# A change to a kernel

A Trainium2 kernel in Tile. Each change is traced through the code before it is run; then its result is given, and at the end why.

## The inputs

From the reference program:

~~~python
D_MODEL = 1024
BATCH = 1
SEQ = 2048
DEPTH = 1
D_SSM = D_MODEL // 2
SSM_GROUP = 16
N_SSM_GROUPS = D_SSM // SSM_GROUP
SSM_STATE = 64
DT_MIN = 0.001
DT_MAX = 0.1
D_CONV = D_MODEL // 2
CONV_WIDTH = 31
N_BRANCH = 2
SPLITS = [D_SSM, D_SSM + D_CONV, D_SSM + 2 * D_CONV, D_SSM + 2 * D_CONV + D_MODEL]
D_IN = D_SSM + 2 * D_CONV + N_BRANCH * D_MODEL
N_GROUPS = 4
N_EXP_PER_GROUP = 8
N_EXPERTS = N_GROUPS * N_EXP_PER_GROUP
TOP_K_INNER = 2
D_FF_EXPERT = D_MODEL // 4
ROW_BLOCK = 128
LN_EPS = 1e-5
ALPHA = (2.0 * DEPTH) ** 0.25
BETA = (8.0 * DEPTH) ** -0.25
kernel_name = "hybrid_s5_conformer_hmoe_deepnorm"
~~~

## The kernel

This version passes the check below. Parts that the changes do not touch are left out, as marked.

~~~python
import math
from contextlib import ExitStack
import concourse.bass as bass
import concourse.tile as tile
from concourse import mybir
from concourse.bass import ds
from concourse._compat import with_exitstack
from concourse.masks import make_identity
F32 = mybir.dt.float32
F32R = mybir.dt.float32r
BF16 = mybir.dt.bfloat16
I32 = mybir.dt.int32
U32 = mybir.dt.uint32
AF = mybir.ActivationFunctionType
OP = mybir.AluOpType
AX = mybir.AxisListType
ET = mybir.EngineType
PSUM = bass.MemoryType.PSUM
DRAM = bass.MemoryType.DRAM
S = 2048
D = 1024
NS = 4
NT = 16
NE = 32
FF = 256
ALPHA = 2.0 ** 0.25
EPS = 1e-5
CAP = 2048
JB = 4
MAGIC = 12582912.0
RSQ = float(0x5F3759DF)
def dap(ap, offset, dims):
    return bass.AP(tensor=ap.tensor, offset=ap.offset + offset, ap=[list(d) for d in dims])
class K:
    pass
def _free(ap):
    n = 1
    for d in ap.shape[1:]:
        n *= d
    return n
class Clocked:
    def __init__(self, eng, cost):
        self.eng, self.cost, self.t = eng, cost, 0.0
    def __getattr__(self, name):
        f = getattr(self.eng, name)
        def call(*args, **kw):
            self.t += self.cost(name, args, kw)
            return f(*args, **kw)
        return call
def dve_cost(name, args, kw):
    n = _free(args[0])
    fast = name in ("tensor_scalar", "tensor_copy", "memset")
    ap = 0.06 if any(not isinstance(v, (int, float)) and _free(v) == 1 for v in args[2:4] if hasattr(v, "shape")) else 0.0
    return 0.16 + ap + n * (0.53e-3 if fast else 1.045e-3)
def pe_cost(name, args, kw):
    if name == "transpose":
        return 0.107
    n = max(_free(args[2]), 64)
    return n / 2400.0 * (4 if args[2].dtype == F32 else 1)
@with_exitstack
def layer(ctx, tc, a, out, dbg=None, upto="all"):
    nc = tc.nc
    A, G, SP = nc.scalar, nc.gpsimd, nc.sync
    V, PE = Clocked(nc.vector, dve_cost), Clocked(nc.tensor, pe_cost)
    dr = ctx.enter_context(tc.tile_pool(name="dr", bufs=1, space=DRAM))
    def dram(name, shape, dt=F32):
        if dbg is not None and name in dbg:
            return dbg[name]
        return dr.tile(shape, dt, name=name)
    cst = ctx.enter_context(tc.tile_pool(name="cst", bufs=1))
    big = ctx.enter_context(tc.tile_pool(name="big", bufs=1))
    wp = ctx.enter_context(tc.tile_pool(name="wp", bufs=1))
    ps = ctx.enter_context(tc.tile_pool(name="ps", bufs=1, space=PSUM))
    NBIG = 9
    def bigt(shape, dt, name):
        n = 1
        for d in shape[1:]:
            n *= d
        return big.tile(shape, dt, name=name, tag="big", bufs=NBIG)
    def pmm(shape, name="mm"):
        return ps.tile(shape, F32, name=name, tag="mm", bufs=4)
    def paux(shape, name="aux"):
        return ps.tile(shape, F32, name=name, tag="aux", bufs=4)
    ident = cst.tile([128, 128], F32, name="ident")
    make_identity(nc, ident[:])
    ones = cst.tile([128, 128], F32, name="ones")
    V.memset(ones, 1.0)
    onesm = cst.tile([128, 128], F32, name="onesm")
# ... lines 89 to 92 left out
    def fill(lead=-4.0):
        n = 0
        while bg and V.t < PE.t + lead:
            k = n % min(len(bg), 2 if bg[0].__name__ == 's5_constants' else 1)
            v = next(bg[k], "end")
            if v == "end":
                bg.pop(k)
            elif v == "wait":
                V.t = max(V.t, PE.t + lead)
            n += 1
    def drain():
        while bg:
            for _ in bg[0]:
                pass
            bg.pop(0)
    BI, BG, BC, CB, LG, LB = 0, 28, 44, 52, 56, 60
    cols = cst.tile([128, 64], F32, name="cols")
    cw = cst.tile([128, 124], F32, name="cw")
    def split(hi, lo, src, src2=None):
        A.activation(hi, src, AF.Copy)
        V.tensor_tensor(lo, src, hi.bitcast(F32), op=OP.subtract)
    def rsqrt(pool, dst, var, shape, tag):
        v = pool.tile(shape, F32, name="rs_v", tag=tag + "v")
        t = pool.tile(shape, F32, name="rs_t", tag=tag + "t")
        V.tensor_scalar(v, var, EPS, None, op0=OP.add)
        V.tensor_scalar(dst.bitcast(I32), v.bitcast(I32), -0.5, RSQ, op0=OP.mult, op1=OP.add)
        for _ in range(3):
            V.tensor_tensor(t, dst, dst, op=OP.mult)
            V.tensor_tensor(t, t, v, op=OP.mult)
            V.tensor_scalar(t, t, -0.5, 1.5, op0=OP.mult, op1=OP.add)
            V.tensor_tensor(dst, dst, t, op=OP.mult)
    class Wt:
        pass
    def wload(parts, nk):
        w = Wt()
        w.nk = nk
        w.raw = wp.tile([128, nk, 128], F32, name="wraw", tag="raw", bufs=1, padded_shape=[128, 8, 128])
        for src, k0 in parts:
            n = src.shape[0] // 128
            SP.dma_start(w.raw[:, k0:k0 + n, :], src.rearrange("(k p) c -> p k c", p=128))
        return w
    def wsplit(w):
        w.hi = wp.tile([128, w.nk, 128], F32R, name="whi", tag="hi", bufs=2, padded_shape=[128, 8, 128])
        w.lo = wp.tile([128, w.nk, 128], F32R, name="wlo", tag="lo", bufs=2, padded_shape=[128, 8, 128])
        split(w.hi, w.lo, w.raw)
    def mm3(p, wh, wl, xh, xl, first, last):
        PE.matmul(p, wh, xh, start=first, stop=False)
        PE.matmul(p, wh, xl, start=False, stop=False)
        PE.matmul(p, wl, xh, start=False, stop=last)
# ... lines 142 to 151 left out
    hd = dram("hd", [S, D])
    pctx = ExitStack()
    ev = pctx.enter_context(tc.tile_pool(name="ev", bufs=1, side="right"))
    p0 = ExitStack()
    P0 = p0.enter_context(tc.tile_pool(name="p0", bufs=1, side="right"))
    px = ExitStack()
    PX = px.enter_context(tc.tile_pool(name="px", bufs=1, side="right"))
    XH = [bigt([128, 8, 512], F32R, f"xh{s}") for s in range(NS)]
    XL = [bigt([128, 8, 512], F32R, f"xl{s}") for s in range(NS)]
    def win(m):
        return wload([(w_in[:, m * 128:(m + 1) * 128], 0)], 8)
    XT = {}
    def xfetch(i):
        XT[i] = PX.tile([128, D], F32, name="xt", bufs=3)
        SP.dma_start(XT[i], x[i * 128:(i + 1) * 128, :])
    def xturn(i, b):
        s, q = divmod(i, 4)
        xt = XT[i]
        pt = paux([128, 4, 128])
        for k in range(4):
            PE.transpose(pt[:, k, :], xt[:, (4 * b + k) * 128:(4 * b + k + 1) * 128], ident)
        hi = XH[s][:, 4 * b:4 * b + 4, q * 128:(q + 1) * 128]
        A.activation(hi, pt, AF.Copy)
        V.tensor_tensor(XL[s][:, 4 * b:4 * b + 4, q * 128:(q + 1) * 128], pt, hi.bitcast(F32), op=OP.subtract)
    def proj(w, s, between=None):
        p = pmm([128, 512])
        for k in range(8):
            if between is not None:
                between(k)
            mm3(p, w.hi[:, k, :], w.lo[:, k, :], XH[s][:, k, :], XL[s][:, k, :], k == 0, k == 7)
        return p
    xfetch(0)
    TILES = [8, 4, 9, 5, 10, 6, 11, 7, 0, 1, 2, 3] + list(range(12, 28))
    WQ = [win(TILES[0])]
    xfetch(1)
    xfetch(2)
    va = PX.tile([64, 128], F32, name="va")
    for r0, nm, n in ((BI, "b_in", 28), (BG, "b_glu", 16), (BC, "b_cout", 8), (CB, "conv_b", 4),
                      (LG, "ln_c_g", 4), (LB, "ln_c_b", 4)):
        SP.dma_start(va[r0:r0 + n, :], a[nm][0].rearrange("(r c) -> r c", c=128))
    vb = PX.tile([124, 128], F32, name="vb")
# ... lines 193 to 206 left out
    slot = [0]
    def later(k, f):
        late.append((slot[0] + k, f))
    def due():
        for e in [e for e in late if e[0] <= slot[0]]:
            late.remove(e)
            e[1]()
# ... lines 214 to 228 left out
    SG = {}
    def cb_evac(j):
        def f(s, p):
            SG[s] = ev.tile([128, 512], F32, name="sg", tag="ev", bufs=4)
            A.activation(SG[s], p, AF.Sigmoid, bias=cols[:, BI + 8 + j:BI + 9 + j])
        return f
    def ca_evac(j):
        def f(s, p):
            vt = SG.pop(s)
            V.scalar_tensor_tensor(vt, p, cols[:, BI + 4 + j:BI + 5 + j], vt, op0=OP.add, op1=OP.mult)
            G.dma_start(vd[j][:, 512 * s:512 * s + 512], vt)
        return f
    sp = pctx.enter_context(tc.tile_pool(name="sp", bufs=1))
    PWr = sp.tile([128, 16, 17], F32, name="PWr")
    PWi = sp.tile([128, 16, 17], F32, name="PWi")
    CTr = sp.tile([128, 16, 16], F32, name="CTr")
    CTi = sp.tile([128, 16, 16], F32, name="CTi")
    BB = sp.tile([128, 16, 2, 16], F32, name="BB")
    rho = sp.tile([128, 16], F32, name="rho")
    dsk = sp.tile([32, 16], F32, name="dsk")
    dmask = sp.tile([32, 16], F32, name="dmask")
    BD = [sp.tile([128, 2, 32], F32, name=f"BD{i}") for i in range(2)]
    def s5_constants():
        n = [0]
        def tmp(shape=None, dt=F32):
            n[0] += 1
            return P0.tile(shape or [128, 16], dt, name=f"t{n[0]}")
        lt = P0.tile([16, 2, 128], F32, name="lt")
        SP.dma_start(lt[:, 0, :], a["lam_re"][0].rearrange("(i t) p -> i (t p)", t=2))
        SP.dma_start(lt[:, 1, :], a["lam_im"][0].rearrange("(i t) p -> i (t p)", t=2))
        ld = P0.tile([16, 2], F32, name="ld")
        SP.dma_start(ld, a["log_dt"][0].rearrange("(i t) -> i t", t=2))
        lx = P0.tile([16, 2, 64], F32, name="lx")
# ... lines 262 to 266 left out
        l3 = P0.tile([128, 3, 16], F32, name="l3")
# ... lines 268 to 272 left out
        for ri, CT in ((0, CTr), (1, CTi)):
            nm = ("ssm_c_re", "ssm_c_im")[ri]
            for h in range(2):
                cl = P0.tile([128, 2, 64], F32, name="cl", bufs=2)
# ... lines 277 to 282 left out
        def vexp(dst, src):
            xc, kf, r, p, e = tmp(), tmp(), tmp(), tmp(), tmp(dt=I32)
            V.tensor_scalar(xc, src, -87.0, 88.0, op0=OP.max, op1=OP.min)
            V.tensor_scalar(kf, xc, 1.4426950408889634, MAGIC, op0=OP.mult, op1=OP.add)
            V.tensor_scalar(kf, kf, MAGIC, None, op0=OP.subtract)
            V.scalar_tensor_tensor(r, kf, -0.693359375, xc, op0=OP.mult, op1=OP.add)
            V.scalar_tensor_tensor(r, kf, 2.12194440e-4, r, op0=OP.mult, op1=OP.add)
            V.tensor_scalar(p, r, 1.0 / 5040.0, None, op0=OP.mult)
            for c in (1.0 / 720.0, 1.0 / 120.0, 1.0 / 24.0, 1.0 / 6.0, 0.5, 1.0):
                V.scalar_tensor_tensor(p, p, c, r, op0=OP.add, op1=OP.mult)
            V.tensor_scalar(e, kf, 127.0, 8388608.0, op0=OP.add, op1=OP.mult)
            V.scalar_tensor_tensor(dst, p, 1.0, e.bitcast(F32), op0=OP.add, op1=OP.mult)
# ... lines 295 to 298 left out
        V.tensor_tensor(t1, lr, dt, op=OP.mult)
        yield
        vexp(mag, t1)
        V.tensor_tensor(th, li, dt, op=OP.mult)
        yield
        kf, r, z, sn, cs = tmp(), tmp(), tmp(), tmp(), tmp()
        V.tensor_scalar(kf, th, 0.6366197723675814, MAGIC, op0=OP.mult, op1=OP.add)
        V.tensor_scalar(kf, kf, MAGIC, None, op0=OP.subtract)
# ... lines 307 to 309 left out
        V.tensor_tensor(z, r, r, op=OP.mult)
# ... lines 311 to 313 left out
        V.scalar_tensor_tensor(sn, sn, 1.0, r, op0=OP.add, op1=OP.mult)
# ... lines 315 to 318 left out
        V.tensor_scalar(cs, cs, 1.0, None, op0=OP.add)
        yield
        q, qa, qb = tmp(), tmp(), tmp()
        V.tensor_scalar(q, kf, 0.25, MAGIC, op0=OP.mult, op1=OP.add)
        V.tensor_scalar(q, q, MAGIC, None, op0=OP.subtract)
        V.scalar_tensor_tensor(q, q, -4.0, kf, op0=OP.mult, op1=OP.add)
        V.tensor_tensor(t1, q, q, op=OP.mult)
        V.tensor_scalar(t2, t1, 1.0, None, op0=OP.is_equal)
        V.tensor_tensor(qb, q, t2, op=OP.mult)
        V.tensor_scalar(qa, t1, -0.5, 1.0, op0=OP.mult, op1=OP.add)
        V.tensor_scalar(t2, t2, -1.0, 1.0, op0=OP.mult, op1=OP.add)
        V.tensor_tensor(qa, qa, t2, op=OP.mult)
        yield
        us, uc = tmp(), tmp()
        V.tensor_tensor(t1, qa, sn, op=OP.mult)
        V.tensor_tensor(t2, qb, cs, op=OP.mult)
        V.tensor_tensor(us, t1, t2, op=OP.add)
        V.tensor_tensor(t1, qa, cs, op=OP.mult)
        V.tensor_tensor(t2, qb, sn, op=OP.mult)
        V.tensor_tensor(uc, t1, t2, op=OP.subtract)
# ... lines 339 to 341 left out
        V.tensor_tensor(ar, mag, uc, op=OP.mult)
        V.tensor_tensor(ai, mag, us, op=OP.mult)
        yield
        am, fr, fi, den = tmp(), tmp(), tmp(), tmp()
        V.tensor_tensor(t1, lr, lr, op=OP.mult)
        V.tensor_tensor(den, li, li, op=OP.mult)
        V.tensor_tensor(den, den, t1, op=OP.add)
# ... lines 349 to 351 left out
        V.tensor_tensor(t1, am, lr, op=OP.mult)
        V.tensor_tensor(t2, ai, li, op=OP.mult)
        V.tensor_tensor(fr, t1, t2, op=OP.add)
        V.tensor_tensor(fr, fr, den, op=OP.mult)
        V.tensor_tensor(t1, ai, lr, op=OP.mult)
        V.tensor_tensor(t2, am, li, op=OP.mult)
        V.tensor_tensor(fi, t1, t2, op=OP.subtract)
        V.tensor_tensor(fi, fi, den, op=OP.mult)
        bl = P0.tile([128, 2, 16, 16], F32, name="bl")
        for ri, nm in ((0, "ssm_b_re"), (1, "ssm_b_im")):
# ... lines 362 to 364 left out
        def cmul(orr, oi, xr_, xi_, yr_, yi_, q1, q2):
            V.tensor_tensor(q1, xr_, yr_, op=OP.mult)
            V.tensor_tensor(q2, xi_, yi_, op=OP.mult)
            V.tensor_tensor(orr, q1, q2, op=OP.subtract)
            V.tensor_tensor(q1, xr_, yi_, op=OP.mult)
            V.tensor_tensor(q2, xi_, yr_, op=OP.mult)
            V.tensor_tensor(oi, q1, q2, op=OP.add)
        def bc(t, k):
            return t.unsqueeze(2).to_broadcast([128, 16, k])
# ... lines 374 to 381 left out
        V.tensor_tensor(rho, mag, mag, op=OP.mult)
        for _ in range(3):
# ... lines 384 to 391 left out
        zrow = PX.tile([32, 256], F32, name="zrow")
# ... lines 393 to 395 left out
        RT = p0.enter_context(tc.tile_pool(name="prt", bufs=1, side="right")).tile([128, 16, 2, 128], F32, name="RT")
# ... lines 397 to 431 left out
    CV = []
    bg.append(s5_constants())
    def xnext(s, k):
        i = 4 * (s + 1) + k // 2
        if i < NT:
            if k % 2 == 0 and i == 4:
                xfetch(4)
                xfetch(5)
            if k % 2 == 0 and i + 2 < NT:
                xfetch(i + 2)
            xturn(i, k % 2)
# ... lines 443 to 451 left out
    up = up_.enter_context(tc.tile_pool(name="up", bufs=1, side="right"))
    def u_evac(j):
        UT = up.tile([128, 16, 128], F32, name="ut", bufs=2)
        def f(s, p):
            o = UT[:, :, 32 * s:32 * s + 32].rearrange("p l c -> p c l")[:, :, ::-1]
            A.activation(o, p.rearrange("p (c l) -> p c l", l=16), AF.Identity, bias=cols[:, BI + j:BI + j + 1])
            if s == 3:
                for g in range(8):
                    A.dma_start(dap(ud[j], g * 32768, [[128, 16], [2048, 16], [1, 128]]), UT[16 * g:16 * g + 16])
        return f
# ... lines 462 to 464 left out
    ss = pctx.enter_context(tc.tile_pool(name="ss", bufs=1, side="right"))
    ST = {}
    def s5_a(i):
        st = ST[i] = K()
        CA = ss.tile([128, 2, 17, 16], F32, name="CA", bufs=2)
        st.CA = CA
        q1 = ss.tile([128, 17, 16], F32, name="q1")
        q2 = ss.tile([128, 17, 16], F32, name="q2")
# ... lines 473 to 476 left out
        V.tensor_tensor(q1, pr, cr, op=OP.mult)
        V.tensor_tensor(q2, pi, ci, op=OP.mult)
        V.tensor_tensor(CA[:, 0], q1, q2, op=OP.subtract)
        V.tensor_tensor(q1, pr, ci, op=OP.mult)
        V.tensor_tensor(q2, pi, cr, op=OP.mult)
        V.scalar_tensor_tensor(CA[:, 1], q1, -1.0, q2, op0=OP.mult, op1=OP.subtract)
        AB = ss.tile([128, 2, 16, 16], F32, name="AB")
# ... lines 484 to 488 left out
        V.tensor_tensor(u1, pr, br, op=OP.mult)
        V.tensor_tensor(u2, pi, bi, op=OP.mult)
        V.tensor_tensor(AB[:, 0], u1, u2, op=OP.subtract)
        V.tensor_tensor(u1, pr, bi, op=OP.mult)
        V.tensor_tensor(u2, pi, br, op=OP.mult)
# ... lines 494 to 499 left out
        ut = ss.tile([128, 2, 2, 128], F32, name="utl", bufs=1)
# ... lines 501 to 503 left out
        rc = ss.tile([128, 2, 128], F32, name="rc")
        SP.dma_start(rc.rearrange("p r c -> p (r c)"), rcd[i])
        st.rc = rc
    def s5_k(i):
        st = ST[i]
        pt = paux([128, 4, 128])
# ... lines 510 to 513 left out
        BT = ss.tile([128, 4, 128], F32, name="BT")
# ... lines 515 to 519 left out
        kt_ = ss.tile([32, 256], F32, name="kt")
        A.activation(kt_[:, 16:256], pk[:, 16:256], AF.Copy)
        def f():
            V.scalar_tensor_tensor(kt_[:, 0:16], dmask, dsk[:, i:i + 1], pk[:, 0:16], op0=OP.mult, op1=OP.add)
            G.dma_start(kd[i][:, 256:512], kt_)
            st.M0 = ss.tile([128, 2, 256], F32, name="M0", bufs=1)
            for par in range(2):
                SP.dma_start(st.M0[:, par, :], dap(kd[i], par * 16 * 512 + 144, [[16, 8], [512, 16], [1, 256]]))
        later(1, f)
    def s5_b(i):
# ... lines 530 to 537 left out
        def f():
            rcos = st.rc[:, 0:1, :].to_broadcast([128, 2, 128])
            rsin = st.rc[:, 1:2, :].to_broadcast([128, 2, 128])
            e1 = ss.tile([128, 2, 128], F32, name="e1")
            e2 = ss.tile([128, 2, 128], F32, name="e2")
            zz = ss.tile([128, 2, 128], F32, name="zz")
# ... lines 544 to 552 left out
            sx = ss.tile([128, 2, 129], F32, name="sx", bufs=2)
# ... lines 554 to 558 left out
    def s5_c(i):
        st = ST.pop(i)
        for par in range(2):
# ... lines 562 to 572 left out
            y1 = ss.tile([128, 2, 128], F32, name="y1", bufs=2)
            y2 = ss.tile([128, 2, 128], F32, name="y2", bufs=2)
            A.activation(y1, py, AF.Square)
            A.activation(y1, y1, AF.Identity, bias=onecol, scale=0.044715)
            def f(y1=y1, y2=y2, py=py):
                V.tensor_tensor(y2, y1, py, op=OP.mult)
                A.activation(y2, y2, AF.Sigmoid, scale=1.5957691216057308)
            def h(y1=y1, y2=y2, py=py, g=g):
                V.tensor_tensor(y1, y2, py, op=OP.mult)
                G.dma_start(dap(yd[g // 8], (g % 8) * 32768, [[128, 128], [16384, 2], [1, 128]]), y1)
            later(1, f)
            later(2, h)
    def g_evac(m):
        def f(s, p):
            gt = ev.tile([128, 512], F32, name="gt", tag="ev", bufs=4)
            A.activation(gt, p, AF.Sigmoid, bias=cols[:, BI + 12 + m:BI + 13 + m])
            A.dma_start(gd[m][s], gt)
        return f
    def s5_step():
        k = slot[0] - base
        i, q = divmod(k, 4)
        if q == 0:
            if 1 <= i <= 16:
                s5_c(i - 1)
            if i < 16:
                later(0, lambda: s5_a(i))
        elif i < 16:
            (None, s5_k, s5_b, lambda i: None)[q](i)
# ... lines 601 to 605 left out
    for _ in range(3):
# ... lines 607 to 613 left out
    def wglu(m):
        return wload([(w_glu[:, m * 128:(m + 1) * 128], 0), (w_glu[:, D + m * 128:D + (m + 1) * 128], 4)], 8)
    def wcout(m):
        return wload([(w_cout[:, m * 128:(m + 1) * 128], 0)], 4)
    wq = [wglu(0)]
    YF = []
# ... lines 620 to 627 left out
    YT = []
    def ysplit(s):
        YT.append(bigt([128, 2, 4, 512], F32R, f"yt{s}"))
        for j in range(4):
            src = YF[j // 2][:, j % 2, :, 32 * s:32 * s + 32].rearrange("p l c -> p c l")
            hi = YT[s][:, 0, j, :].rearrange("p (c l) -> p c l", l=16)
            A.activation(hi, src, AF.Copy)
            V.tensor_tensor(YT[s][:, 1, j, :].rearrange("p (c l) -> p c l", l=16), src, hi.bitcast(F32),
                            op=OP.subtract)
    gx = ExitStack()
    gp = gx.enter_context(tc.tile_pool(name="gp", bufs=1, side="right"))
    M = {}
    def gload(m, s):
        g = gp.tile([128, 512], F32, name="gl", bufs=4)
        SP.dma_start(g, gd[m][s])
        return g
    def conv_norm(s):
        cs = gp.tile([128, 4, 512], F32, name="cs", bufs=1)
        q = gp.tile([128, 2, 512], F32, name="cq", bufs=1)
# ... lines 647 to 655 left out
        PE.matmul(pm, onesm, t, start=True, stop=True)
# ... lines 657 to 673 left out
        rs = gp.tile([128, 4], F32, name="rs")
# ... lines 675 to 680 left out
        PE.matmul(pr, ones, dg, start=True, stop=True)
# ... lines 682 to 694 left out
    def norms():
        for s in range(NS):
            yield from conv_norm(s)
    bg.append(norms())
    ysplit(0)
    for m in range(8):
        w = wq[m]
        for s in range(NS):
# ... lines 703 to 716 left out
            sb = gp.tile([128, 512], F32, name="sb", bufs=2)
# ... lines 718 to 724 left out
    def csplit(s):
        ct = bigt([128, 2, 4, 512], F32R, f"ct{s}")
        cr = gp.tile([128, 4, 512], F32, name="cr", tag="cs", bufs=1)
        SP.dma_start(cr, cn[s])
        for j in range(2):
            split(ct[:, 0, 2 * j:2 * j + 2, :], ct[:, 1, 2 * j:2 * j + 2, :], cr[:, 2 * j:2 * j + 2, :])
        CT2.append(ct)
# ... lines 732 to 753 left out
    rc_ = ctx.enter_context(tc.tile_pool(name="rcp", bufs=1))
    dx = ExitStack()
    dp = dx.enter_context(tc.tile_pool(name="dp", bufs=1, side="right"))
    acc = dram("acc", [S, D])
    td = dram("td", [NE * CAP, 2], I32)
    WO = []
    for q in range(4):
        wo = bigt([128, 2, 2, D], F32R, f"wo{q}")
        for k in range(2):
            raw = wp.tile([128, D], F32, name="wor", tag="raw", bufs=1, padded_shape=[128, 1024])
# ... lines 764 to 766 left out
    bout = dp.tile([128, D], F32, name="bout")
    SP.dma_start(bout, dap(a["b_out"], 0, [[0, 128], [1, D]]))
    R = {}
    def xres(i):
        R[i] = dp.tile([128, D], F32, name="R", bufs=3)
        SP.dma_start(R[i], x[i * 128:(i + 1) * 128, :])
    xres(0)
    g1 = dp.tile([128, D], F32, name="g1")
    b1 = dp.tile([128, D], F32, name="b1")
    SP.dma_start(g1, dap(a["ln1_g"], 0, [[0, 128], [1, D]]))
    SP.dma_start(b1, dap(a["ln1_b"], 0, [[0, 128], [1, D]]))
    wr = rc_.tile([128, 8, 40], F32, name="wr")
    G.memset(wr, 0.0)
    SP.dma_start(wr[:, :, 0:4], a["w_route_group"][0].rearrange("(k p) c -> p k c", p=128))
    SP.dma_start(wr[:, :, 8:40], a["w_route_expert"][0].rearrange("(k p) c -> p k c", p=128))
    br_ = rc_.tile([128, 40], F32, name="br_")
    G.memset(br_, -1e30)
    SP.dma_start(br_[:, 0:4], dap(a["b_route_group"], 0, [[0, 128], [1, 4]]))
    SP.dma_start(br_[:, 8:40], dap(a["b_route_expert"], 0, [[0, 128], [1, 32]]))
    fl = dp.tile([128, 128], I32, name="fl")
    G.memset(fl, 1 << 20)
    for q in range(8):
        SP.dma_start(td[q * 8192:(q + 1) * 8192, :].rearrange("(p r) c -> p (r c)", p=128), fl)
    tokid = rc_.tile([128, NT], I32, name="tokid")
    G.iota(tokid, pattern=[[128, NT]], base=0, channel_multiplier=1)
    io32 = rc_.tile([128, 32], F32, name="io32")
    G.iota(io32, pattern=[[1, 32]], base=0, channel_multiplier=0, allow_small_or_imprecise_dtypes=True)
    tri = rc_.tile([128, 128], BF16, name="tri")
    onb = rc_.tile([128, 128], BF16, name="onb")
    G.memset(onb, 1.0)
    G.affine_select(tri, onb, pattern=[[1, 128]], compare_op=OP.is_gt, fill=0.0, base=0, channel_multiplier=-1)
    ohs = rc_.tile([128, 32], BF16, name="ohs")
    G.memset(ohs, 0.0)
    cnt = rc_.tile([1, 33], I32, name="cnt")
    MH = {}
    def msplit(i):
        s, q = divmod(i, 4)
        mh = wp.tile([128, 8, 128], F32R, name="mh", tag="hi", bufs=2)
        ml = wp.tile([128, 8, 128], F32R, name="ml", tag="lo", bufs=2)
        split(mh, ml, M[s][:, :, 128 * q:128 * q + 128])
        MH[i] = (mh, ml)
    def outproj(i, h):
        mh, ml = MH[i]
        p = pmm([128, 512])
        for k in range(8):
            c = slice(512 * h, 512 * h + 512)
            wo = WO[k // 2]
            PE.matmul(p, mh[:, k, :], wo[:, 0, k % 2, c], start=k == 0, stop=False)
            PE.matmul(p, mh[:, k, :], wo[:, 1, k % 2, c], start=False, stop=False)
            PE.matmul(p, ml[:, k, :], wo[:, 0, k % 2, c], start=False, stop=k == 7)
        return p
    def norm(pool, R, g, b):
        st = pool.tile([128, 2, 6], F32, name="n_st", bufs=2)
        for h in range(2):
            V.bn_stats(st[:, h, :], R[:, 512 * h:512 * h + 512])
        mv = pool.tile([128, 2], F32, name="n_mv", bufs=2)
        V.bn_aggr(mv, st)
        rs = pool.tile([128, 1], F32, name="n_rs", bufs=2)
        rsqrt(pool, rs, mv[:, 1:2], [128, 1], "n_")
        nm = pool.tile([128, 1], F32, name="n_nm", bufs=2)
        V.scalar_tensor_tensor(nm, mv[:, 0:1], -1.0, rs, op0=OP.mult, op1=OP.mult)
        A.activation(R, R, AF.Identity, bias=nm, scale=rs)
        V.tensor_tensor(R, R, g, op=OP.mult)
        V.tensor_tensor(R, R, b, op=OP.add)
    def radd(i, h, p):
        V.tensor_tensor(R[i][:, 512 * h:512 * h + 512], R[i][:, 512 * h:512 * h + 512], p, op=OP.add)
    def hstore(i):
        SP.dma_start(hd[i * 128:(i + 1) * 128, :], R[i])
        ah = dp.tile([128, D], F32, name="ah", bufs=1)
        A.activation(ah, R[i], AF.Copy, scale=ALPHA)
        A.dma_start(acc[i * 128:(i + 1) * 128, :], ah)
    HT = {}
    def hturn(i):
        hT = HT[i] = dp.tile([128, 8, 128], F32, name="hT", bufs=1)
        for b in range(2):
            pt = paux([128, 4, 128])
            for k in range(4):
                PE.transpose(pt[:, k, :], R[i][:, (4 * b + k) * 128:(4 * b + k + 1) * 128], ident)
            A.activation(hT[:, 4 * b:4 * b + 4, :], pt, AF.Copy)
    PZ = {}
    def logits(i):
        hT = HT.pop(i)
        pz = PZ[i] = paux([128, 40])
        for k in range(8):
            PE.matmul(pz, hT[:, k, :], wr[:, k, :], start=k == 0, stop=k == 7)
    RT_ = {}
    def rtile(n, name, dt=F32):
        return dp.tile([128, n] if isinstance(n, int) else [128] + n, dt, name=name, bufs=2)
    def route1(i):
# ... lines 856 to 858 left out
        V.tensor_tensor(z, pz, br_, op=OP.add)
        m8, i8 = t(8, "r_m8"), t(8, "r_i8", U32)
        V.max(m8, z[:, 0:8])
        V.max_index(i8, m8, z[:, 0:8])
        gi, nm = t(1, "r_gi"), t(1, "r_nm")
        V.tensor_scalar(nm, m8[:, 0:1], -1.0, None, op0=OP.mult)
        V.tensor_copy(gi, i8[:, 0:1])
        sp_, sm_ = t(4, "r_sp"), t(4, "r_sm")
        A.activation(sp_, z[:, 0:4], AF.Sigmoid, bias=nm, scale=1.0)
        A.activation(sm_, z[:, 0:4], AF.Sigmoid, bias=m8[:, 0:1], scale=-1.0)
        oh4 = t(4, "r_oh4")
        V.tensor_scalar(oh4, io32[:, 0:4], gi, None, op0=OP.is_equal)
# ... lines 871 to 877 left out
        dv, gt = t(1, "r_dv"), t(2, "r_gt")
        V.tensor_tensor(dv, e8[:, 0:1], e8[:, 1:2], op=OP.subtract)
        A.activation(gt[:, 0:1], dv, AF.Sigmoid)
        A.activation(gt[:, 1:2], dv, AF.Sigmoid, scale=-1.0)
        ef = t(2, "r_ef")
        V.tensor_copy(ef, j8[:, 0:2])
        V.scalar_tensor_tensor(ef, gi.to_broadcast([128, 2]), 8.0, ef, op0=OP.mult, op1=OP.add)
# ... lines 885 to 890 left out
        V.tensor_tensor(sp_, sp_, sm_, op=OP.mult)
        pg = t(1, "r_pg")
        V.tensor_reduce(pg, sp_, axis=AX.X, op=OP.add)
        V.reciprocal(pg, pg)
        sd = t([2, 2], "r_sd", I32)
        V.tensor_scalar(sd[:, :, 1].bitcast(F32), gt, pg, None, op0=OP.mult)
        V.tensor_copy(sd[:, :, 0], tokid[:, i:i + 1].to_broadcast([128, 2]))
        RT_[i] = (ef, oh, ob, sd)
    def rank(i):
        ef, oh, ob, sd = RT_[i]
        pk = paux([128, 32])
        PE.matmul(pk, tri, ob, start=True, stop=False)
        PE.matmul(pk, onb, ohs, start=False, stop=True)
        PZ[i] = pk
    def route2(i):
        ef, oh, ob, sd = RT_.pop(i)
        pk = PZ.pop(i)
        V.tensor_tensor(ohs, ohs, ob, op=OP.add)
        V.tensor_tensor(oh, oh, pk.unsqueeze(1).to_broadcast([128, 2, 32]), op=OP.mult)
        rk = rtile(2, "r_rk")
        V.tensor_reduce(rk, oh, axis=AX.X, op=OP.add)
        sl = rtile(2, "r_sl", I32)
        V.scalar_tensor_tensor(sl, ef, float(CAP), rk, op0=OP.mult, op1=OP.add)
        for k in range(2):
            G.indirect_dma_start(out=td, out_offset=bass.IndirectOffsetOnAxis(ap=sl[:, k:k + 1], axis=0),
                                 in_=sd[:, k, :], in_offset=None)
    def xscale(i):
        V.scalar_tensor_tensor(R[i], R[i], ALPHA, bout, op0=OP.mult, op1=OP.add)
    msplit(0)
    xscale(0)
    P_ = {}
    for i in range(NT + 2):
        if i + 1 < NT:
            xres(i + 1)
        if i < NT:
            P_[i, 0] = outproj(i, 0)
        if 2 <= i + 1 and 0 <= i - 2:
            rank(i - 2)
        if 1 <= i <= NT:
# ... lines 930 to 940 left out
        if 1 <= i <= NT:
            hturn(i - 1)
            logits(i - 1)
            route1(i - 1)
    pc = paux([128, 32])
    PE.matmul(pc, onb, ohs, start=True, stop=True)
    V.tensor_copy(cnt[:, 0:32], pc[0:1, :])
    V.tensor_reduce(cnt[:, 32:33], pc[0:1, :], axis=AX.X, op=OP.max)
    dx.close()
    if upto == "R":
        return
    wg, wu, wd = a["w_gate"][0], a["w_up"][0], a["w_down"][0]
    ex = ExitStack()
    ep = ex.enter_context(tc.tile_pool(name="ep", bufs=1, side="right"))
    XB = []
    for i in range(2):
        xb = ep.tile([128, D], F32, name=f"xb{i}")
        G.memset(xb, 0.0)
        XB.append(xb)
    class Ex:
        def __init__(self, e):
            self.e = e
            self.n = 0
        def rows(self, w):
            e = self.e
            return (w[e] if isinstance(e, int) else w[ds(e, 1)][0]).rearrange("(k p) f -> p k f", p=128)
        def load_gu(self):
            self.raw = bigt([128, 8, 512], F32, "eraw")
            SP.dma_start(self.raw[:, :, 0:256], self.rows(wg))
            SP.dma_start(self.raw[:, :, 256:512], self.rows(wu))
        def load_dn(self):
            self.rd = ep.tile([128, 2, D], F32, name="erd", bufs=1)
            SP.dma_start(self.rd, self.rows(wd))
        def step(self, n=1):
            for _ in range(n):
                k = self.n
                if k >= 6:
                    return
                self.n += 1
                if k == 0:
                    self.gu = [bigt([128, 2, 4, 512], F32R, "egu") for _ in range(2)]
                    self.dn = bigt([128, 2, 2, D], F32R, "edn")
                if k < 4:
                    t, r = self.gu[k // 2], k % 2
                    split(t[:, 0, 2 * r:2 * r + 2, :], t[:, 1, 2 * r:2 * r + 2, :], self.raw[:, 2 * k:2 * k + 2, :])
                else:
                    split(self.dn[:, 0, k - 4, :], self.dn[:, 1, k - 4, :], self.rd[:, k - 4, :])
    nblk = [0]
    class Blk:
        pass
    ENG = [ET.PE, ET.Activation, ET.DVE, ET.Pool]
    ALL = ENG + [ET.SP]
    def blocks_of(e):
        c = nc.values_load(cnt[0:1, e:e + 1], engines=ENG, min_val=0, max_val=S)
        ix = ep.tile([128, JB, 2], I32, name="ix", bufs=3)
        SP.dma_start(ix, dap(td, e * CAP * 2, [[2, 128], [256, JB], [1, 2]]))
        bl = []
        for b in range(JB):
            o = Blk()
            o.e, o.b, o.ix = e, b, ix
            o.cond = ExitStack if b == 0 else (lambda b=b: tc.If(c > 128 * b))
            bl.append(o)
        return bl
    def gather(o):
        o.xb = XB[nblk[0] % 2]
        nblk[0] += 1
        with o.cond():
            G.indirect_dma_start(out=o.xb, out_offset=None, in_=hd,
                                 in_offset=bass.IndirectOffsetOnAxis(ap=o.ix[:, o.b, 0:1], axis=0),
                                 bounds_check=S - 1, oob_is_err=False)
    def turn(o):
        o.hi = wp.tile([128, 8, 128], F32R, name="bh", tag="hi", bufs=2)
        o.lo = wp.tile([128, 8, 128], F32R, name="bl_", tag="lo", bufs=2)
        pts = [paux([128, 4, 128]) for _ in range(2)]
        with o.cond():
            for b in range(2):
                for k in range(4):
                    PE.transpose(pts[b][:, k, :], o.xb[:, (4 * b + k) * 128:(4 * b + k + 1) * 128], ident)
        with o.cond():
            for b in range(2):
                A.activation(o.hi[:, 4 * b:4 * b + 4, :], pts[b], AF.Copy)
        with o.cond():
            for b in range(2):
                V.tensor_tensor(o.lo[:, 4 * b:4 * b + 4, :], pts[b], o.hi[:, 4 * b:4 * b + 4, :].bitcast(F32),
                                op=OP.subtract)
    def gateup(o, gu):
        p = o.p = pmm([128, 512])
        with o.cond():
            for k in range(8):
                t = gu[k // 4]
                PE.matmul(p, o.hi[:, k, :], t[:, 0, k % 4, :], start=k == 0, stop=False)
                PE.matmul(p, o.hi[:, k, :], t[:, 1, k % 4, :], start=False, stop=False)
                PE.matmul(p, o.lo[:, k, :], t[:, 0, k % 4, :], start=False, stop=k == 7)
    def act(o):
        hid = o.h = ep.tile([128, FF], F32, name="hid", bufs=2)
        with o.cond():
            A.activation(hid, o.p[:, 0:FF], AF.Silu)
        with o.cond():
            V.tensor_tensor(hid, hid, o.p[:, FF:2 * FF], op=OP.mult)
    def turnh(o):
        pt = paux([128, 2, 128])
        with o.cond():
            for k in range(2):
                PE.transpose(pt[:, k, :], o.h[:, 128 * k:128 * k + 128], ident)
        o.hh = ep.tile([128, 2, 128], F32R, name="hh", bufs=2)
        o.hl = ep.tile([128, 2, 128], F32R, name="hl", bufs=2)
        with o.cond():
            A.activation(o.hh, pt, AF.Copy)
        with o.cond():
            V.tensor_tensor(o.hl, pt, o.hh.bitcast(F32), op=OP.subtract)
    def down(o, dn):
        p = [pmm([128, 512]) for _ in range(2)]
        with o.cond():
            for h in range(2):
                c = slice(512 * h, 512 * h + 512)
                for k in range(2):
                    PE.matmul(p[h], o.hh[:, k, :], dn[:, 0, k, c], start=k == 0, stop=False)
                    PE.matmul(p[h], o.hh[:, k, :], dn[:, 1, k, c], start=False, stop=False)
                    PE.matmul(p[h], o.hl[:, k, :], dn[:, 0, k, c], start=False, stop=k == 1)
        y = ep.tile([128, D], F32, name="yy", bufs=2)
        wt = o.ix[:, o.b, 1:2].bitcast(F32)
        with o.cond():
            for h in range(2):
                A.activation(y[:, 512 * h:512 * h + 512], p[h], AF.Copy, scale=wt)
        with o.cond():
            G.indirect_dma_start(out=acc, out_offset=bass.IndirectOffsetOnAxis(ap=o.ix[:, o.b, 0:1], axis=0),
                                 in_=y, in_offset=None, bounds_check=S - 1, oob_is_err=False, compute_op=OP.add)
    W = [Ex(e) for e in range(NE)]
    W[0].load_gu()
    W[0].load_dn()
    W[0].step(6)
    W[1].load_gu()
    W[1].load_dn()
    blocks = blocks_of(0)
    gather(blocks[0])
    gather(blocks[1])
    turn(blocks[0])
    prev = None
    n = 0
    while n < len(blocks):
        o = blocks[n]
        nx = W[o.e + 1] if o.e + 1 < NE else None
        if o.b == 0:
            if nx is not None:
                blocks += blocks_of(o.e + 1)
            if o.e + 2 < NE:
                W[o.e + 2].load_gu()
        gateup(o, W[o.e].gu)
        if nx is not None and o.b == 0:
            nx.step(4)
        act(o)
        if n + 1 < len(blocks):
            turn(blocks[n + 1])
        if nx is not None and o.b == 0:
            nx.step(2)
            if o.e + 2 < NE:
                W[o.e + 2].load_dn()
        if prev is not None:
            down(prev, W[prev.e].dn)
        if n + 2 < len(blocks):
            gather(blocks[n + 2])
        turnh(o)
        prev = o
        n += 1
    down(prev, W[prev.e].dn)
    mx = nc.values_load(cnt[0:1, NE:NE + 1], engines=ALL, min_val=0, max_val=S)
    with tc.If(mx > 128 * JB):
        with tc.For_i(0, NE, 1) as e:
            c = nc.values_load(cnt[0:1, ds(e, 1)], engines=ALL, min_val=0, max_val=S)
            with tc.If(c > 128 * JB):
                w = Ex(e)
                w.load_gu()
                w.load_dn()
                w.step(6)
                with tc.For_i(JB, S // 128, 1) as b:
                    with tc.If(c > b * 128):
                        o = Blk()
                        o.cond = ExitStack
                        o.b = 0
                        o.ix = ep.tile([128, 1, 2], I32, name="ixo", bufs=1)
                        SP.dma_start(o.ix[:, 0, :], td[ds(e * CAP + b * 128, 128), :])
                        gather(o)
                        turn(o)
                        gateup(o, w.gu)
                        act(o)
                        turnh(o)
                        down(o, w.dn)
    ex.close()
    fp = ctx.enter_context(tc.tile_pool(name="fp", bufs=1, side="right"))
    g2 = fp.tile([128, D], F32, name="g2")
    b2 = fp.tile([128, D], F32, name="b2")
    SP.dma_start(g2, dap(a["ln2_g"], 0, [[0, 128], [1, D]]))
    SP.dma_start(b2, dap(a["ln2_b"], 0, [[0, 128], [1, D]]))
    for i in range(NT):
        R = fp.tile([128, D], F32, name="F", bufs=4)
        SP.dma_start(R, acc[i * 128:(i + 1) * 128, :])
        norm(fp, R, g2, b2)
        G.dma_start(out[0, i * 128:(i + 1) * 128, :], R)
_INS = ["x", "w_in", "b_in", "lam_re", "lam_im", "log_dt", "ssm_b_re", "ssm_b_im", "ssm_c_re", "ssm_c_im",
# ... lines 1140 to 1142 left out
def kernel(**inputs):
    import numpy as np
    import concourse.bacc as bacc
    from concourse.bass_utils import run_bass_kernel_spmd
    nc = bacc.Bacc("TRN2", target_bir_lowering=False, num_devices=1)
    arrays, args = {}, {}
    for name in _INS:
        v = np.ascontiguousarray(inputs[name])
        arrays[f"in_{name}_dram"] = v
        args[name] = nc.dram_tensor(f"in_{name}_dram", v.shape, mybir.dt.from_np(v.dtype), kind="ExternalInput").ap()
    out = nc.dram_tensor("out_0_dram", (1, S, D), F32, kind="ExternalOutput").ap()
    with tile.TileContext(nc) as tc:
        layer(tc, args, out)
    r = run_bass_kernel_spmd(nc, [arrays], core_ids=[0])
    return r.results[0]["out_0_dram"]
~~~

## The check

Each version is built for the chip and then run in the instruction-level simulator with its race detector on. The run must end, and the outputs must be finite and agree with the reference within bounds. A version can fail by a data race, a semaphore race, a deadlock, NaN or inf, wrong values, a read of memory that it has not written, or a refusal by the build. The simulator fills memory that was never written with NaN and refuses most reads of bytes that still belong to an earlier tile. Tile gives a tile its slot at its first write; tiles of one tag take their slots in the order in which the code first writes them, while other ready work may be reordered; a deadlock over slots is found when the kernel is built.

## Change 1, to the kernel above

~~~diff
--- before.py
+++ after.py
@@ -952,11 +952,17 @@
     wg, wu, wd = a["w_gate"][0], a["w_up"][0], a["w_down"][0]
     ex = ExitStack()
     ep = ex.enter_context(tc.tile_pool(name="ep", bufs=1, side="right"))
-    XB = []
-    for i in range(2):
-        xb = ep.tile([128, D], F32, name=f"xb{i}")
-        G.memset(xb, 0.0)
-        XB.append(xb)
+    XA = [ep.tile([128, D], F32, name=f"xa{i}") for i in range(3)]
+    XE = [ep.tile([128, D], F32, name=f"xe{i}") for i in range(2)]
+    for t in XA + XE:
+        G.memset(t, 0.0)
+    def pairs(n, name, shape, dt=F32):
+        return [ep.tile(shape, dt, name=f"{name}{i}") for i in range(n)]
+    BH, BL = [[wp.tile([128, 8, 128], F32R, name=f"{nm}{i}", tag=tag, bufs=2) for i in range(2)]
+              for nm, tag in (("bh", "hi"), ("bl", "lo"))]
+    HH = pairs(2, "hh", [128, 2, 128], F32R)
+    HL = pairs(2, "hl", [128, 2, 128], F32R)
+    IXC = pairs(2, "ixc", [128, 2], I32)
     class Ex:
         def __init__(self, e):
             self.e = e
@@ -964,12 +970,11 @@
         def rows(self, w):
             e = self.e
             return (w[e] if isinstance(e, int) else w[ds(e, 1)][0]).rearrange("(k p) f -> p k f", p=128)
-        def load_gu(self):
+        def load(self):
             self.raw = bigt([128, 8, 512], F32, "eraw")
             SP.dma_start(self.raw[:, :, 0:256], self.rows(wg))
             SP.dma_start(self.raw[:, :, 256:512], self.rows(wu))
-        def load_dn(self):
-            self.rd = ep.tile([128, 2, D], F32, name="erd", bufs=1)
+            self.rd = bigt([128, 2, D], F32, "erd")
             SP.dma_start(self.rd, self.rows(wd))
         def step(self, n=1):
             for _ in range(n):
@@ -985,146 +990,129 @@
                     split(t[:, 0, 2 * r:2 * r + 2, :], t[:, 1, 2 * r:2 * r + 2, :], self.raw[:, 2 * k:2 * k + 2, :])
                 else:
                     split(self.dn[:, 0, k - 4, :], self.dn[:, 1, k - 4, :], self.rd[:, k - 4, :])
-    nblk = [0]
-    class Blk:
-        pass
     ENG = [ET.PE, ET.Activation, ET.DVE, ET.Pool]
     ALL = ENG + [ET.SP]
-    def blocks_of(e):
-        c = nc.values_load(cnt[0:1, e:e + 1], engines=ENG, min_val=0, max_val=S)
-        ix = ep.tile([128, JB, 2], I32, name="ix", bufs=3)
-        SP.dma_start(ix, dap(td, e * CAP * 2, [[2, 128], [256, JB], [1, 2]]))
-        bl = []
-        for b in range(JB):
-            o = Blk()
-            o.e, o.b, o.ix = e, b, ix
-            o.cond = ExitStack if b == 0 else (lambda b=b: tc.If(c > 128 * b))
-            bl.append(o)
-        return bl
-    def gather(o):
-        o.xb = XB[nblk[0] % 2]
-        nblk[0] += 1
-        with o.cond():
-            G.indirect_dma_start(out=o.xb, out_offset=None, in_=hd,
-                                 in_offset=bass.IndirectOffsetOnAxis(ap=o.ix[:, o.b, 0:1], axis=0),
-                                 bounds_check=S - 1, oob_is_err=False)
-    def turn(o):
-        o.hi = wp.tile([128, 8, 128], F32R, name="bh", tag="hi", bufs=2)
-        o.lo = wp.tile([128, 8, 128], F32R, name="bl_", tag="lo", bufs=2)
-        pts = [paux([128, 4, 128]) for _ in range(2)]
-        with o.cond():
-            for b in range(2):
-                for k in range(4):
-                    PE.transpose(pts[b][:, k, :], o.xb[:, (4 * b + k) * 128:(4 * b + k + 1) * 128], ident)
-        with o.cond():
-            for b in range(2):
-                A.activation(o.hi[:, 4 * b:4 * b + 4, :], pts[b], AF.Copy)
-        with o.cond():
-            for b in range(2):
-                V.tensor_tensor(o.lo[:, 4 * b:4 * b + 4, :], pts[b], o.hi[:, 4 * b:4 * b + 4, :].bitcast(F32),
-                                op=OP.subtract)
-    def gateup(o, gu):
-        p = o.p = pmm([128, 512])
-        with o.cond():
-            for k in range(8):
-                t = gu[k // 4]
-                PE.matmul(p, o.hi[:, k, :], t[:, 0, k % 4, :], start=k == 0, stop=False)
-                PE.matmul(p, o.hi[:, k, :], t[:, 1, k % 4, :], start=False, stop=False)
-                PE.matmul(p, o.lo[:, k, :], t[:, 0, k % 4, :], start=False, stop=k == 7)
-    def act(o):
-        hid = o.h = ep.tile([128, FF], F32, name="hid", bufs=2)
-        with o.cond():
-            A.activation(hid, o.p[:, 0:FF], AF.Silu)
-        with o.cond():
-            V.tensor_tensor(hid, hid, o.p[:, FF:2 * FF], op=OP.mult)
-    def turnh(o):
+    CNT, IX = {}, {}
+    def table(e):
+        CNT[e] = nc.values_load(cnt[0:1, e:e + 1], engines=ENG, min_val=0, max_val=S)
+        IX[e] = ep.tile([128, JB, 2], I32, name="ix", bufs=4)
+        SP.dma_start(IX[e], dap(td, e * CAP * 2, [[2, 128], [256, JB], [1, 2]]))
+    def gather(xb, idx):
+        G.indirect_dma_start(out=xb, out_offset=None, in_=hd,
+                             in_offset=bass.IndirectOffsetOnAxis(ap=idx, axis=0),
+                             bounds_check=S - 1, oob_is_err=False)
+    def turn(xb, hi, lo):
+        for b in range(2):
+            pt = paux([128, 4, 128])
+            for k in range(4):
+                PE.transpose(pt[:, k, :], xb[:, (4 * b + k) * 128:(4 * b + k + 1) * 128], ident)
+            A.activation(hi[:, 4 * b:4 * b + 4, :], pt, AF.Copy)
+            V.tensor_tensor(lo[:, 4 * b:4 * b + 4, :], pt, hi[:, 4 * b:4 * b + 4, :].bitcast(F32), op=OP.subtract)
+    def gateup(hi, lo, gu):
+        p = pmm([128, 512])
+        for k in range(8):
+            t = gu[k // 4]
+            PE.matmul(p, hi[:, k, :], t[:, 0, k % 4, :], start=k == 0, stop=False)
+            PE.matmul(p, hi[:, k, :], t[:, 1, k % 4, :], start=False, stop=False)
+            PE.matmul(p, lo[:, k, :], t[:, 0, k % 4, :], start=False, stop=k == 7)
+        return p
+    def act(p):
+        hid = ep.tile([128, FF], F32, name="hid", bufs=2)
+        A.activation(hid, p[:, 0:FF], AF.Silu)
+        V.tensor_tensor(hid, hid, p[:, FF:2 * FF], op=OP.mult)
+        return hid
+    def turnh(hid, hh, hl):
         pt = paux([128, 2, 128])
-        with o.cond():
+        for k in range(2):
+            PE.transpose(pt[:, k, :], hid[:, 128 * k:128 * k + 128], ident)
+        A.activation(hh, pt, AF.Copy)
+        V.tensor_tensor(hl, pt, hh.bitcast(F32), op=OP.subtract)
+    def down(hh, hl, dn, ixc):
+        y = ep.tile([128, D], F32, name="yy", bufs=2)
+        for h in range(2):
+            p = pmm([128, 512])
+            c = slice(512 * h, 512 * h + 512)
             for k in range(2):
-                PE.transpose(pt[:, k, :], o.h[:, 128 * k:128 * k + 128], ident)
-        o.hh = ep.tile([128, 2, 128], F32R, name="hh", bufs=2)
-        o.hl = ep.tile([128, 2, 128], F32R, name="hl", bufs=2)
-        with o.cond():
-            A.activation(o.hh, pt, AF.Copy)
-        with o.cond():
-            V.tensor_tensor(o.hl, pt, o.hh.bitcast(F32), op=OP.subtract)
-    def down(o, dn):
-        p = [pmm([128, 512]) for _ in range(2)]
-        with o.cond():
-            for h in range(2):
-                c = slice(512 * h, 512 * h + 512)
-                for k in range(2):
-                    PE.matmul(p[h], o.hh[:, k, :], dn[:, 0, k, c], start=k == 0, stop=False)
-                    PE.matmul(p[h], o.hh[:, k, :], dn[:, 1, k, c], start=False, stop=False)
-                    PE.matmul(p[h], o.hl[:, k, :], dn[:, 0, k, c], start=False, stop=k == 1)
-        y = ep.tile([128, D], F32, name="yy", bufs=2)
-        wt = o.ix[:, o.b, 1:2].bitcast(F32)
-        with o.cond():
-            for h in range(2):
-                A.activation(y[:, 512 * h:512 * h + 512], p[h], AF.Copy, scale=wt)
-        with o.cond():
-            G.indirect_dma_start(out=acc, out_offset=bass.IndirectOffsetOnAxis(ap=o.ix[:, o.b, 0:1], axis=0),
-                                 in_=y, in_offset=None, bounds_check=S - 1, oob_is_err=False, compute_op=OP.add)
+                PE.matmul(p, hh[:, k, :], dn[:, 0, k, c], start=k == 0, stop=False)
+                PE.matmul(p, hh[:, k, :], dn[:, 1, k, c], start=False, stop=False)
+                PE.matmul(p, hl[:, k, :], dn[:, 0, k, c], start=False, stop=k == 1)
+            A.activation(y[:, c], p, AF.Copy, scale=ixc[:, 1:2].bitcast(F32))
+        G.indirect_dma_start(out=acc, out_offset=bass.IndirectOffsetOnAxis(ap=ixc[:, 0:1], axis=0),
+                             in_=y, in_offset=None, bounds_check=S - 1, oob_is_err=False, compute_op=OP.add)
     W = [Ex(e) for e in range(NE)]
-    W[0].load_gu()
-    W[0].load_dn()
+    def pend(e):
+        return HH[e % 2], HL[e % 2], W[e].dn, IXC[e % 2]
+    def unit(e, b):
+        hi, lo = BH[(e + b) % 2], BL[(e + b) % 2]
+        p = gateup(hi, lo, W[e].gu)
+        if b == 0 and e + 1 < NE:
+            W[e + 1].step(4)
+        if b and b + 1 < JB:
+            with tc.If(CNT[e] > 128 * (b + 1)):
+                gather(XA[e % 3] if b % 2 else XE[e % 2], IX[e][:, b + 1, 0:1])
+        hid = act(p)
+        def rest(nxt):
+            if nxt is not None:
+                turn(*nxt)
+            if b == 0:
+                if e:
+                    down(*pend(e - 1))
+            else:
+                down(HH[e % 2], HL[e % 2], W[e].dn, IXC[e % 2])
+            V.tensor_copy(IXC[e % 2], IX[e][:, b, :])
+            turnh(hid, HH[e % 2], HL[e % 2])
+        def over():
+            rest((XA[(e + 1) % 3], BH[(e + 1) % 2], BL[(e + 1) % 2]) if e + 1 < NE else None)
+        if b + 1 == JB:
+            over()
+        else:
+            with tc.If(CNT[e] > 128 * (b + 1)) as c:
+                x = XE[e % 2] if b % 2 == 0 else XA[e % 3]
+                rest((x, BH[(e + b + 1) % 2], BL[(e + b + 1) % 2]))
+                unit(e, b + 1)
+            with c.Else():
+                over()
+    def extra(e):
+        with tc.If(CNT[e] > 128):
+            gather(XE[e % 2], IX[e][:, 1, 0:1])
+    W[0].load()
+    W[1].load()
     W[0].step(6)
-    W[1].load_gu()
-    W[1].load_dn()
-    blocks = blocks_of(0)
-    gather(blocks[0])
-    gather(blocks[1])
-    turn(blocks[0])
-    prev = None
-    n = 0
-    while n < len(blocks):
-        o = blocks[n]
-        nx = W[o.e + 1] if o.e + 1 < NE else None
-        if o.b == 0:
-            if nx is not None:
-                blocks += blocks_of(o.e + 1)
-            if o.e + 2 < NE:
-                W[o.e + 2].load_gu()
-        gateup(o, W[o.e].gu)
-        if nx is not None and o.b == 0:
-            nx.step(4)
-        act(o)
-        if n + 1 < len(blocks):
-            turn(blocks[n + 1])
-        if nx is not None and o.b == 0:
-            nx.step(2)
-            if o.e + 2 < NE:
-                W[o.e + 2].load_dn()
-        if prev is not None:
-            down(prev, W[prev.e].dn)
-        if n + 2 < len(blocks):
-            gather(blocks[n + 2])
-        turnh(o)
-        prev = o
-        n += 1
-    down(prev, W[prev.e].dn)
+    for e in range(3):
+        table(e)
+    gather(XA[0], IX[0][:, 0, 0:1])
+    gather(XA[1], IX[1][:, 0, 0:1])
+    extra(0)
+    turn(XA[0], BH[0], BL[0])
+    for e in range(NE):
+        if e + 2 < NE:
+            W[e + 2].load()
+            gather(XA[(e + 2) % 3], IX[e + 2][:, 0, 0:1])
+        if e + 3 < NE:
+            table(e + 3)
+        if e + 1 < NE:
+            extra(e + 1)
+        unit(e, 0)
+        if e + 1 < NE:
+            W[e + 1].step(2)
+    down(*pend(NE - 1))
     mx = nc.values_load(cnt[0:1, NE:NE + 1], engines=ALL, min_val=0, max_val=S)
     with tc.If(mx > 128 * JB):
         with tc.For_i(0, NE, 1) as e:
             c = nc.values_load(cnt[0:1, ds(e, 1)], engines=ALL, min_val=0, max_val=S)
             with tc.If(c > 128 * JB):
                 w = Ex(e)
-                w.load_gu()
-                w.load_dn()
+                w.load()
                 w.step(6)
                 with tc.For_i(JB, S // 128, 1) as b:
                     with tc.If(c > b * 128):
-                        o = Blk()
-                        o.cond = ExitStack
-                        o.b = 0
-                        o.ix = ep.tile([128, 1, 2], I32, name="ixo", bufs=1)
-                        SP.dma_start(o.ix[:, 0, :], td[ds(e * CAP + b * 128, 128), :])
-                        gather(o)
-                        turn(o)
-                        gateup(o, w.gu)
-                        act(o)
-                        turnh(o)
-                        down(o, w.dn)
+                        ix = ep.tile([128, 2], I32, name="ixo", bufs=1)
+                        SP.dma_start(ix, td[ds(e * CAP + b * 128, 128), :])
+                        gather(XA[0], ix[:, 0:1])
+                        turn(XA[0], BH[0], BL[0])
+                        hid = act(gateup(BH[0], BL[0], w.gu))
+                        turnh(hid, HH[0], HL[0])
+                        down(HH[0], HL[0], w.dn, ix)
     ex.close()
     fp = ctx.enter_context(tc.tile_pool(name="fp", bufs=1, side="right"))
     g2 = fp.tile([128, D], F32, name="g2")
~~~

### Trace

1. Hunks in order.
- XB (2 tiles) becomes XA (3) and XE (2), all memset. BH/BL take tags "hi"/"lo" with 2 tiles each. HH, HL and IXC become fixed pairs in `ep`.
- `load_gu`/`load_dn` merge into `load`. `erd` leaves `ep` (bufs=1) for `bigt`, so tag "big" (NBIG = 9) gets a fifth tile per expert.
- The per-operation `o.cond()` bodies go. `table`, `gather`, `turn`, `gateup`, `act`, `turnh` and `down` become plain, and "ix" goes from 3 to 4 buffers.
- `unit(e, b)` nests blocks in If/Else. `extra` gathers block 1 under an If.
- The main loop loads expert e+2 and its gather, then table e+3, then runs `unit(e,0)`, then `W[e+1].step(2)`.
- The overflow loop uses XA[0], BH[0], BL[0], HH[0], HL[0].

2. XA/XE contents: does a gather or turn meet a wrong buffer? Block 0 of e sits in XA[e%3] and block 1 in XE[e%2]. In `unit(e,1)`, b%2 is 1, so block 2 is gathered into XA[e%3], and that unit's `x` is XA[e%3]. In `unit(e,2)` block 3 goes to XE[e%2], and `x` is XE[e%2]. Meanwhile XA[(e+1)%3] and XA[(e+2)%3] hold the next experts. Rows skipped by `bounds_check` keep finite bytes from `G.memset(t, 0.0)` or earlier gathers. This closes.

3. BH parity: `unit(e,b)` reads BH[(e+b)%2]; the continuing branch turns into BH[(e+b+1)%2], matching `unit(e,b+1)`. The ending branch turns into BH[(e+1)%2], read by `unit(e+1,0)`. With b = 1 that is the buffer just read by `gateup`, which precedes it in code, so Tile's WAR tracking orders them.

4. HH/IXC: who writes before `down` reads? For e = 0, b = 0, `if e:` skips `down`, then IXC[0], HH[0] and HL[0] are written in whichever branch is taken. `unit(1,0)` reads `pend(0)`, index 0, and writes index 1. For b = 1 the pending block of the same expert is consumed before `V.tensor_copy(IXC[e % 2], IX[e][:, b, :])`. The values are in order.

5. Tag "ix": tables 0, 1, 2 first, then table 3 during e = 0, four live. At e = 1 table 4 needs IX[0]'s slot; its last reader is `V.tensor_copy` in `unit(0,·)`, before it in code. This fits in 4.

6. Tag "big": each expert tile is up to 8*512*4 = 16384 bytes and there are 9 slots. Can the fifth tile per expert fit? First writes in code order are raw0, rd0, raw1, rd1, then `W[0].step(6)`: gu0a, gu0b, dn0. That is 7, and raw0 and rd0 are released after their splits, leaving 5: raw1, rd1, gu0a, gu0b, dn0.

7. Trip e = 0: `W[2].load()` adds raw2, rd2, making 7. In `unit(0,0)`, `W[1].step(4)` first-writes gu1a (k=0) and gu1b (k=2), making 9. That is exactly full. After k = 3 raw1 is released. The gateups of expert 0 finish inside `unit(0,0)`, releasing gu0a and gu0b. Then `W[1].step(2)` first-writes dn1 and releases rd1. Live now: dn0, raw2, rd2, gu1a, gu1b, dn1, six. dn0 stays because its last `down` is `down(*pend(e - 1))` inside `unit(1,0)`.

8. Trip e = 1: `W[3].load()` first-writes raw3 and rd3, making 8. `unit(1,0)` runs `gateup`, then `W[2].step(4)`. At k = 0 gu2a takes the ninth slot. At k = 2 `t = self.gu[1]` is first written by `A.activation` in `split`, a tenth tile. Live tiles: dn0, gu1a, gu1b, dn1, raw2, rd2, raw3, rd3, gu2a.

9. Which of those nine can be released before gu2b's first write?
- raw2 is read by steps k = 2 and 3, themselves at or behind gu2b's write.
- rd2 is read by `W[2].step(2)`, after the unit.
- raw3 and rd3 are read one trip later.
- gu2a and dn1 are used in trip 2.
- gu1a and gu1b are read again by `unit(1,1)` to `unit(1,3)` inside the If that comes later in code.
- dn0's last reader is `down` in `rest`, in the If and Else branches after `step(4)`; with expert 0 possibly multi-block, the same dn0 is still read there.

So the only releases available come from the If/Else of `unit(1,0)`.

10. Can that If be taken first? It is opened by `with tc.If(CNT[e] > 128 * (b + 1)) as c:` after `W[e + 1].step(4)`. An If is one discrete unit whose inside cannot interleave with outside instructions, so `down(*pend(0))` cannot be pulled out alone. Its data needs only `hid`, so whole-unit hoisting ahead of the split is not excluded by data. But the split instructions stand before the conditional region in the code. If they must be finished before the region is scheduled, gu2b waits on dn0 or gu1, whose releases lie beyond it. Step order within the tag cannot help, because raw3 and rd3 are first-written earlier.

11. Does the former code's count explain the 9? Formerly at the same point: dn0, gu1a, gu1b, dn1, raw2, raw3, gu2a, gu2b, which is 8. rd lived in `ep`. The change adds rd2 and rd3, giving 10, and NBIG is untouched. The disagreement is real, and it repeats on middle trips: at e = 15 dn14, gu15 (2), dn15, raw16, rd16, raw17, rd17, gu16 (2) is 10. In the last trips no load is issued, so e = 30 has 8.

12. PSUM: `pmm` has four buffers; `gateup` holds one until `act`, and `down` takes two in turn, evacuated by ScalarE. `paux` has four; `turn` and `turnh` take three. The eight banks fit, and no two tiles share one. GpSimd touches only SBUF and DRAM here, as the Trainium skill's PSUM page requires.

13. `ep` space: XA+XE against XB adds 12 KiB and `erd` leaves with 8 KiB, so growth is about 4 KiB plus small index tiles. The overflow loop's `w.load()` and `w.step(6)` need five big slots, available after the main loop.

14. Weighing: buffer parities and indices close. The standing fault is tag "big": in trip e = 1 a tenth live tile is demanded before the conditional that frees dn0 and gu1. This does not depend on run-time counts, so the slot cycle is expected while the kernel is built, before any value could go wrong. The residual doubt is whether the scheduler would hoist the whole If. The forecast is a slot deadlock.

Verdict before the run: it deadlocks (chance of passing: 10 in 100).

### Result

The version deadlocked.

~~~text
DeadlockException: Deadlock detected!
Tile hid_10943 (needed by I-10873, BassTileConditionalBlock from kernel.py::1069) is waiting for a slot of tag 'hid' (without tag= or offset=, a tile's tag is its name) of pool 'ep' (bufs=2); all of that tag's slots are held by hid_10817, hid_10870.
If the tiles on a line above must be live at the same time, raise bufs= for their tag or give some of them another tag.
  line 1142, in kernel: with tile.TileContext(nc) as tc:
~~~

## Trying a fix

The message says that the conditional at line 1069, `with tc.If(CNT[e] > 128 * (b + 1)) as c:`, needs a third `hid` while `bufs=2` are held. `unit` calls `act(p)` before that If, and `turnh(hid, ...)` reads the tile in both branches, so it is released only after the whole conditional. The body calls `unit(e, b + 1)`: block 0's tile stays held round block 1, and both round block 2. Likely these are hid_10817, hid_10870 and hid_10943; block 3 would make four. The recursive `unit(e, b + 1)` set it off. Four slots or storage not released by scope would repair it. At most two values are needed at once, so a fixed pair, like `HH` and `HL`, suffices without more space; the overflow call uses it too.

~~~diff
--- before.py
+++ after.py
@@ -964,4 +964,5 @@
     HL = pairs(2, "hl", [128, 2, 128], F32R)
     IXC = pairs(2, "ixc", [128, 2], I32)
+    HID = pairs(2, "hid", [128, FF])
     class Ex:
         def __init__(self, e):
@@ -1017,6 +1018,5 @@
             PE.matmul(p, lo[:, k, :], t[:, 0, k % 4, :], start=False, stop=k == 7)
         return p
-    def act(p):
-        hid = ep.tile([128, FF], F32, name="hid", bufs=2)
+    def act(p, hid):
         A.activation(hid, p[:, 0:FF], AF.Silu)
         V.tensor_tensor(hid, hid, p[:, FF:2 * FF], op=OP.mult)
@@ -1051,5 +1051,5 @@
             with tc.If(CNT[e] > 128 * (b + 1)):
                 gather(XA[e % 3] if b % 2 else XE[e % 2], IX[e][:, b + 1, 0:1])
-        hid = act(p)
+        hid = act(p, HID[(e + b) % 2])
         def rest(nxt):
             if nxt is not None:
@@ -1111,5 +1111,5 @@
                         gather(XA[0], ix[:, 0:1])
                         turn(XA[0], BH[0], BL[0])
-                        hid = act(gateup(BH[0], BL[0], w.gu))
+                        hid = act(gateup(BH[0], BL[0], w.gu), HID[0])
                         turnh(hid, HH[0], HL[0])
                         down(HH[0], HL[0], w.dn, ix)
~~~

Each `hid` buffer is rewritten only after the `turnh` that reads its old value, in nested blocks and at the next expert, so access tracking orders it and no third slot is asked for. Space stays at two tiles. The open risk is tag `big`: at e = 1 the second `gu` tile of expert 2 is a tenth against `NBIG = 9`. It builds only if the whole conditional that frees `dn0` may be scheduled ahead of that split, which its data allow. Chance of passing: 58 in 100.

The patched version deadlocked.

~~~text
DeadlockException: Deadlock detected!
Tile egu_11210 (needed by I-11216, InstActivation from kernel.py::112) is waiting for a slot of tag 'big' of pool 'big' (bufs=9); all of that tag's slots are held by edn_10674, edn_10810, egu_10808, egu_10809, egu_11209, eraw_10756, eraw_11157, erd_10759, erd_11160.
If the tiles on a line above must be live at the same time, raise bufs= for their tag or give some of them another tag.
  line 1142, in kernel: with tile.TileContext(nc) as tc:
~~~

### A second try, on top of the first

The `hid` fault is gone; the `big` fault it hid now shows. The message names a tenth tile, egu_11210, against nine holders. In code order these match expert 0's `dn`, expert 1's `dn` and `gu` pair, expert 2's first `gu` tile, and `raw` and `rd` of experts 2 and 3. It is steps 8 and 9 of the trace: `W[e + 2].load()` takes raw3 and rd3 before `W[2].step(4)`, while dn0 and gu1 wait for the later conditional. The merged `load`, with `erd` in `big`, set this off. A repair must keep nine alive. rd3 is not needed until the next trip, so its load can follow `W[e + 1].step(2)`. This keeps the early gate/up load and costs no SBUF, unlike a tenth slot of 16 KiB.

~~~diff
--- before.py
+++ after.py
@@ -973,7 +973,11 @@
             return (w[e] if isinstance(e, int) else w[ds(e, 1)][0]).rearrange("(k p) f -> p k f", p=128)
         def load(self):
+            self.load_gu()
+            self.load_dn()
+        def load_gu(self):
             self.raw = bigt([128, 8, 512], F32, "eraw")
             SP.dma_start(self.raw[:, :, 0:256], self.rows(wg))
             SP.dma_start(self.raw[:, :, 256:512], self.rows(wu))
+        def load_dn(self):
             self.rd = bigt([128, 2, D], F32, "erd")
             SP.dma_start(self.rd, self.rows(wd))
@@ -1087,5 +1091,5 @@
     for e in range(NE):
         if e + 2 < NE:
-            W[e + 2].load()
+            W[e + 2].load_gu()
             gather(XA[(e + 2) % 3], IX[e + 2][:, 0, 0:1])
         if e + 3 < NE:
@@ -1096,4 +1100,6 @@
         if e + 1 < NE:
             W[e + 1].step(2)
+        if e + 2 < NE:
+            W[e + 2].load_dn()
     down(*pend(NE - 1))
     mx = nc.values_load(cnt[0:1, NE:NE + 1], engines=ALL, min_val=0, max_val=S)
~~~

A middle trip now begins with the old `dn`, the current `gu` pair and `dn`, the next `raw` and `rd`, and one further `raw`: seven. The next `gu` pair makes nine, with no wait on the conditional. After it, dn and rd come to six at most. The tag runs exactly full, so a release that itself lies behind the write waiting for its slot would still deadlock. The values of the nested branches remain untested, since both runs stopped in the build. Chance of passing: 66 in 100.

The patched version passed the check.

The run confirms both repairs together in the check's build and simulation; the patched version was not run on a chip. They cure the two slot faults. The second gives up the early `rd` load, which now follows the unit, but keeps the early gate/up load. The first repair was also run without the second, and the build then stopped at tag `big`; the second was not run without the first.

## Why change 1 failed

Two rules of Tile bear on the case. A tile is released only after all its accessors, and an If/Else is taken as one unit, so a tile written before it and read in it stays held round whatever is nested there. And tiles of one tag are first written in code order, so a prefetch written early takes its slot ahead of the tile that needs it first. Before the change blocks were flat, with `turnh(o)` before the next `act`, and `erd` lay outside tag `big`.

On a chip. The build stops while the instructions are being ordered, so no program exists and nothing reaches a chip.

The trace in hindsight. The verdict, a deadlock, was right, but the first fault met was missed. No step counts `hid`: steps 12 and 13 go from PSUM to `ep` bytes without asking how many such tiles the recursion keeps live.

False as the cause of the first result: step 14, "The standing fault is tag "big": in trip e = 1". The build stopped first over `hid`, whose nesting already arises in trip e = 0.

The `big` fault was real as well. The second run bears out the counts of steps 8 and 9: with `hid` mended, the build stopped at the tenth tile. It also answers the doubt of step 10 by its outcome, since the conditional did not go ahead of the split, though it does not show why. The patched version has nine at that point.

False in step 10: "Its data needs only `hid`". `down(*pend(0))` reads HH[0], HL[0], dn0 and IXC[0] and not `hid`; the conditional as a whole also reads gu1 and the gathered rows.

To carry over. When flat conditional blocks become recursive If/Else calls, count for every rotating tag the tiles written before the conditional and read in either branch, and those whose last reader in code comes after the nested call, and compare the depth with `bufs`. After one slot fault is found, finish the count for the other tags, tiles taken early by a prefetch included, since a build may name only the one that stops it.
